# A change to a kernel

A Trainium2 kernel in raw Bass. Each change is traced through the code before it is run; then its result is given, and at the end why.

## The inputs

From the reference program:

~~~python
D_MODEL = 1024
BATCH = 1
SEQ = 1024
DEPTH = 1
RET_HEADS = 4
RET_HEAD_DIM = 128
RET_WIDTH = RET_HEADS * RET_HEAD_DIM
RET_CHUNK = 128
ROPE_BASE = 10000.0
SGU_GROUPS = 4
SGU_GROUP_DIM = 128
SGU_WIDTH = SGU_GROUPS * SGU_GROUP_DIM
SGU_CHUNK = 128
MIX_WIDTH = RET_WIDTH + SGU_WIDTH
PROJ_WIDTH = 4 * RET_WIDTH + 2 * SGU_WIDTH
D_FF = 2816
CONV_WIDTH = 3
EPS = 1e-6
_first_inputs = first_inputs
_narrow_inputs = first_inputs
D_MIX = D_MODEL
CONV_CH = D_MIX // 2
CONV_GROUPS = 8
N_HEADS = 8
HEAD_DIM = 64
ATT_CH = N_HEADS * HEAD_DIM
CONV_WIDTH_2 = 31
GRID_W = 64
MAX_KH = 8
KW = 16
PROJ_OUT = 3 * CONV_CH + 4 * ATT_CH
_first_inputs_2 = second_inputs
_narrow_inputs_2 = second_inputs
SB_HEADS = D_MODEL // (2 * HEAD_DIM)
SWA_HEADS = D_MODEL // (2 * HEAD_DIM)
SWA_KV_HEADS = max(1, SWA_HEADS // 4)
SB_WIDTH = SB_HEADS * HEAD_DIM
SWA_WIDTH = SWA_HEADS * HEAD_DIM
SWA_KV_WIDTH = SWA_KV_HEADS * HEAD_DIM
MIX_WIDTH_3 = SB_WIDTH + SWA_WIDTH
BLOCK = 128
def setup_inputs(seed=0):
    out = dict(first_inputs(seed))
    for name, value in second_inputs(seed + 1).items():
        if name != "x":
            out[name + "_2"] = value
    for name, value in third_inputs(seed + 2).items():
        if name != "x":
            out[name + "_3"] = value
    return out
def setup_inputs(seed=0):
    import zlib
    import numpy as np
    out = dict(_drawn_inputs(seed))
    spreads = {}
    factors = {}
    for name, (base, spread) in spreads.items():
        noise = np.random.default_rng([zlib.crc32(name.encode()), seed]).standard_normal(out[name].shape)
        drawn = base * np.exp(spread * noise) if base else spread * noise
        out[name] = __import__('jax').numpy.asarray(drawn.astype(out[name].dtype))
    for name, factor in factors.items():
        out[name] = (out[name] * factor).astype(out[name].dtype)
    return out
~~~

## The kernel

This version passes the check below. Parts that the changes do not touch are left out, as marked.

~~~python
from contextlib import ExitStack, contextmanager
import concourse.bass as bass
from concourse import mybir
import numpy as np
ALU = mybir.AluOpType
ACT = mybir.ActivationFunctionType
F32 = mybir.dt.float32
F32R = mybir.dt.float32r
BF16 = mybir.dt.bfloat16
AX_X = mybir.AxisListType.X
P = 128
S = 1024
# ... lines 13 to 15 left out
CH = 128
# ... lines 17 to 27 left out
TAPS = 31
PAD = TAPS // 2
GRID_W = 64
ROWS = S // GRID_W
# ... lines 32 to 36 left out
REL_PAD = 2 * GRID_W
# ... lines 38 to 40 left out
BAND = 2 * CH
# ... lines 42 to 44 left out
    at = 0
# ... lines 46 to 56 left out
def shape_constants():
# ... lines 58 to 70 left out
    at = 0
# ... lines 72 to 89 left out
    w = np.arange(GRID_W)
    start = np.clip(w - KW // 2, 0, GRID_W - KW)
# ... lines 92 to 148 left out
    def to(self, name, *at):
        return self._tell(1, name, at)
    def landed(self, name, *at):
        return self._tell(16, name, at)
    def on(self, name, *at):
        value = self.values[(name, *at)] if self.values else 1
        return self.semaphore(name), value
# ... lines 156 to 158 left out
    def wait_ge(self, sem, value):
        if self.passed.get(sem.name, 0) < value:
            self.passed[sem.name] = value
            self.e.wait_ge(sem, value)
B1, MLP1, B2, B3, MLP3 = 0, 32, 98, 136, 162
N_TILES = 228
PAIRS = 4
# ... lines 166 to 175 left out
        first, step = {"a": (0, 2), "b": (1, 2), "z": (8, 1), "pw": (12, 1), "q": (14, 4), "v": (15, 4), "k": (16, 4),
                       "gate": (17, 4)}[name]
# ... lines 178 to 200 left out
class Memory:
    def __init__(self, nc, psum):
        self.nc, self.psum = nc, psum
        self.place = {}
        at = self.at
# ... lines 206 to 229 left out
        self.nq2 = at("na_q2", Z, [P, ROWS, P])
        self.nk = [at(f"na_k{i}", Z + 8192 + 4096 * i, [P, S]) for i in range(2)]
        self.nv, self.ngate = at("na_v", Z + 16384, [P, S]), at("na_gate", Z + 20480, [P, S])
        self.nvtok = at("na_vtok", Z + 24576, [P, 15, P])
        self.nbias = at("na_bias", Z + 32256, [P, REL_H, GRID_W])
        self.nprob = [at(f"na_prob{i}", Z + 36096 + 2048 * i, [P, HALF]) for i in range(2)]
        self.npt = [at(f"na_pt{i}", Z + 40192 + 2048 * i, [P, HALF]) for i in range(2)]
        self.seen = at("na_seen", Z + 44288, [P, GRID_W])
# ... lines 238 to 261 left out
        self.square = at("attn_square", 54752, [P, BAND])
# ... lines 263 to 267 left out
        self.wbias = [at(f"swa_bias{i}", W + 16384 + 2048 * i, [P, 2, BAND]) for i in range(2)]
        self.wprob = [at(f"swa_p{i}", W + at_p, [P, 2, BAND]) for i, at_p in enumerate((24576, 26624, 20480))]
# ... lines 270 to 272 left out
    def at(self, name, offset, shape, dt=F32):
        return self.nc.alloc_sbuf_tensor_at(name, shape, dt, offset=offset)
    def c(self, name, n=P):
        at = CONST_COLS[name]
        return self.common[:, at:at + n]
    def v(self, name, i=0):
        at = VEC[name] + i
# ... lines 280 to 286 left out
def halves():
    return [(h, slice(h * HALF, (h + 1) * HALF)) for h in range(2)]
def key_row(r):
    return min(max(r - KH // 2, 0), ROWS - KH)
# ... lines 291 to 293 left out
        at, end = (NCH - 1 - qb) * CH, S
# ... lines 295 to 301 left out
class TensorProgram:
    def __init__(self, nc, mem, s):
        self.q, self.pe, self.m, self.on, self.to = Queue(nc.tensor), nc.tensor, mem, s.on, s.to
        self.tile, self.n_acc, self.n_wide = 0, 0, 0
        self.emptied = {b: () for b in range(8)}
    def take(self, made, first, n, *emptied):
        for b in range(first, first + n):
            for e in self.emptied[b]:
                self.q.wait_ge(*self.on(*e))
            self.emptied[b] = emptied
        self.m.place[made] = self.m.banks(first, n)
        return self.m.place[made]
    def acc(self, made, *emptied):
        self.n_acc += 1
        return self.take(made, 2 * ((self.n_acc - 1) % 2), 2, *emptied)
    def wide(self, made, *emptied):
        self.n_wide += 1
        return self.take(made, 4 + 2 * ((self.n_wide - 1) % 2), 2, *emptied)
# ... lines 320 to 323 left out
    def gemm(self, out, n_k, w_hi, w_lo, at, src):
        for k in range(n_k):
            for part, (w, low) in enumerate(((w_hi, 0), (w_lo, 0), (w_hi, 1))):
                for half, s in halves():
                    ins = self.pe.matmul(out[:, s], w[:, k, at:at + P], src(k, low)[:, s],
                                         start=(k == 0 and part == 0), stop=(k == n_k - 1 and part == 2))
        return ins
    def project(self, *emptied):
        t = self.tile
        self.q.wait_ge(*self.on("w_lo", t))
        out = self.acc(("proj", t), *emptied)
# ... lines 335 to 367 left out
    def column_mean(self, ones, src, told, *emptied):
        out = self.wide(told, *emptied)
        for half, s in halves():
            self.pe.matmul(out[:, s], self.m.c(ones), src[:, s], start=True, stop=True).then_inc(*self.to(*told, half))
    def transposes(self, out, src, n=NCH, step=CH, first=0):
        for b in range(n):
            at = (first + b) * step
            ins = self.pe.transpose(out[:, b * P:(b + 1) * P], src[:, at:at + P], self.m.c("ident"))
# ... lines 376 to 401 left out
    def retention(self):
        pe, q, m, on, to = self.pe, self.q, self.m, self.on, self.to
# ... lines 404 to 407 left out
        at = REL_PAD
        onehot, rel = spare[0:BUCKETS, at:at + REL_BAND], spare[0:BUCKETS, at + 2 * REL_BAND:at + 2 * REL_BAND + SWA_HEADS]
        pe.matmul(out[0:SWA_HEADS, 0:REL_BAND], rel, onehot, start=True, stop=True).then_inc(*to("pe_band"))
        for h in range(RET_HEADS):
# ... lines 412 to 417 left out
            for n in range(NCH):
                c = slice(n * CH, (n + 1) * CH)
# ... lines 420 to 427 left out
            for n in range(NCH - 1):
                c = slice(n * CH, (n + 1) * CH)
# ... lines 430 to 434 left out
            for n in range(NCH):
                c = slice(n * CH, (n + 1) * CH)
# ... lines 437 to 443 left out
    def gating(self):
        pe, q, m, on, to = self.pe, self.q, self.m, self.on, self.to
        for g in range(SGU_GROUPS):
# ... lines 447 to 461 left out
            for n in range(NCH):
                c = slice(n * CH, (n + 1) * CH)
# ... lines 464 to 476 left out
        pe, q, m, on, to = self.pe, self.q, self.m, self.on, self.to
# ... lines 478 to 503 left out
        q, m, on = self.q, self.m, self.on
# ... lines 505 to 518 left out
    def neighbourhood(self):
        m, q, on, to = self.m, self.q, self.on, self.to
        rows = PAIRS * ROWS
# ... lines 522 to 525 left out
        out = self.take(("pe_nvT", 0, 0), 6, 2, ("act_nvtok", 0, 0))
        self.transposes(out, m.nv, n=8, step=64).then_inc(*to("pe_nvT", 0, 0))
        self.project(("act_gb", 0))
        out = self.take(("pe_nvT", 0, 1), 4, 2, ("act_nvtok", 0, 1))
# ... lines 530 to 536 left out
        for step in range(rows + 2):
            p, r = divmod(step, ROWS)
# ... lines 539 to 548 left out
                self.na_mean(p - 1)
            elif r == 3 and 0 < p < PAIRS:
                self.na_values(p, 1)
            elif r == 13 and p < PAIRS - 1:
                self.na_values(p + 1, 0)
            if p == PAIRS - 1 and r == 9:
                out = self.beside(("pe_cln_mean",), ("dve_cln_cent", 3))
                self.sum_tiles(out, "mean512", [m.y[:, k, :] for k in range(4)], lambda k: ("dve_tap", k, TAPS - 1),
                               "pe_cln_mean")
            elif p == PAIRS - 1 and 11 <= r < 15:
                self.cln_square(r - 11)
        self.run(rest, 16)
        self.na_mean(PAIRS - 1)
        for _ in rest:
            pass
    def cln_square(self, k):
        if k == 0:
            self.cln_var = self.beside(("pe_cln_var",), ("act_cln_rstd", 1))
        self.q.wait_ge(*self.on("act_cln_sq", k))
        for half, s in halves():
            self.pe.matmul(self.cln_var[:, s], self.m.c("mean512"), self.m.c_sq[:, s], start=(k == 0), stop=(k == 3),
                           skip_group_check=True).then_inc(*self.to("pe_cln_var", k, half))
    def beside(self, made, *emptied):
        return self.take(made, 2 * ((self.running + 1 - B2) % 2), 2, *emptied)
    def na_values(self, p, half):
        self.q.wait_ge(*self.on("act_nv", p))
        out = self.beside(("pe_nvT", p, half), ("act_nvtok", p, half))
        self.transposes(out, self.m.nv, n=(8, 7)[half], step=64, first=8 * half).then_inc(*self.to("pe_nvT", p, half))
    def na_mean(self, p):
        self.q.wait_ge(*self.on("act_nsq", p))
        out = self.beside(("pe_nmean", p), ("act_nrstd", p, 1))
        for half, s in halves():
            self.pe.matmul(out[:, s], self.m.c("mean64"), self.m.nsq[p][:, s], start=True, stop=True).then_inc(
                *self.to("pe_nmean", p, half))
    def na_scores(self, step):
        p, r = divmod(step, ROWS)
        m, ks = self.m, key_row(r)
        out = self.take(("pe_nscore", p, r), 4 + r % 2, 1, ("dve_nmax", p, r))
        self.q.wait_ge(*self.on("act_nk", p))
        self.q.wait_ge(*self.on("act_nq", p))
        self.pe.matmul(out, m.nq2[:, r, :], m.nk[p % 2][:, ks * GRID_W:(ks + KH) * GRID_W], start=True,
                       stop=True).then_inc(*self.to("pe_nscore", p, r))
    def na_turn(self, step):
        p, r = divmod(step, ROWS)
        out = self.take(("pe_nturn", p, r), 6, 1, ("act_nturn", p, r))
        self.q.wait_ge(*self.on("dve_nprob", p, r))
        self.transposes(out, self.m.nprob[r % 2], n=4).then_inc(*self.to("pe_nturn", p, r))
# ... lines 596 to 608 stand in the diff
        out = self.take(("pe_pw_mean", n), first, 2, ("act_pw_rstd", n, 1))
        for half, s in halves():
            self.pe.matmul(out[:, s], self.m.c("mean64"), self.m.pw_sq[n % 2][:, s], start=True, stop=True).then_inc(
                *self.to("pe_pw_mean", n, half))
    def pointwise(self):
        q, m, on, to = self.q, self.m, self.on, self.to
        for pair in range(2):
            t = self.tile
            q.wait_ge(*on("w_lo", t))
            out = [self.take(("pw", 2 * pair + j), 4 * pair + 2 * j, 2, ("act_pw_sq", 2 * pair + j)) for j in range(2)]
            w_hi, w_lo = self.weights(t, 2 * P)
            for k in range(4):
                for j in range(2):
                    for part, (w, src) in enumerate(((w_hi, m.c_hi), (w_lo, m.c_hi), (w_hi, m.c_lo))):
                        if part == 0:
                            q.wait_ge(*on("act_c_hi", k))
                        if part == 2:
                            q.wait_ge(*on("dve_c_lo", k))
                        for half, s in halves():
                            ins = self.pe.matmul(out[j][:, s], w[:, k, j * P:(j + 1) * P], src[k][:, s],
                                                 start=(k == 0 and part == 0), stop=(k == 3 and part == 2))
                    if k == 3:
                        ins.then_inc(*to("pw", 2 * pair + j))
                if pair and k < 2:
                    self.pw_mean(k, 2 * k)
            self.tile += 1
    def pw_means(self):
        self.pw_mean(2, 4)
        self.pw_mean(3, 6)
    def means_after_mix2(self):
        q, m, on = self.q, self.m, self.on
        q.wait_ge(*on("dve_n5_acc", KD - 1))
        self.column_mean("mean1024", m.n_acc, ("pe_n5_mean",), ("act_n5_rstd", 1))
        q.wait_ge(*on("dve_l1_acc", KD - 1))
        self.column_mean("mean1024", m.m_acc, ("pe_l1_mean",), ("dve_l1_cent", KD - 1))
        out = self.wide(("pe_l1_var",), ("dve_l1_var", 1))
        self.sum_tiles(out, "mean1024", [(m.m_buf0, m.m_buf1)[k % 2][:] for k in range(KD)], lambda k: ("act_l1_sq", k),
                       "pe_l1_var")
    def kv(self):
        q, m, on, to = self.q, self.m, self.on, self.to
        assert self.n_acc % 2 == 0
        self.project_pair(lambda k: ("act_l1_hi", k), lambda k: ("dve_l1_lo", k), ("act_k2",), ("act_kvt",))
        self.project(("act_svraw", 0))
        q.wait_ge(*on("act_kvt"))
        self.transposes(self.wide(("pe_kvT",), ("act_v2",)), m.kvt).then_inc(*to("pe_kvT"))
        self.project(("act_sk", 0))
        q.wait_ge(*on("act_svraw", 0))
        self.transposes(self.wide(("pe_svtok", 0), ("act_svtok", 0)), m.svraw).then_inc(*to("pe_svtok", 0))
        self.project(("act_sq", 0))
    def background(self, jobs):
        for t, first_bank, emptied in jobs:
            self.running = t
            self.q.wait_ge(*self.on("w_lo", t))
            out = self.take(("proj", t), first_bank, 2, emptied)
# ... lines 663 to 672 left out
    def attention(self):
# ... lines 674 to 677 left out
        for step in range(end):
            p, i = divmod(step, n_chunks)
# ... lines 680 to 695 left out
            if i == VTOK and p < PAIRS - 1:
                self.q.wait_ge(*self.on("act_svraw", p + 1))
                out = self.take(("pe_svtok", p + 1), own, 2, ("act_svtok", p + 1))
# ... lines 699 to 707 left out
        for step in range(2, PAIRS * NCH + OUT):
            if step < PAIRS * NCH:
                self.window_scores(step)
            if step == MEAN:
                self.q.wait_ge(*self.on("dve_sacc", PAIRS - 1, STICK_DONE[-1]))
                out = self.take(("pe_n6_mean",), 2, 2, ("act_n6_rstd", 1))
# ... lines 714 to 726 left out
    def means(self, out, ones, src, told):
        for half, s in halves():
            self.pe.matmul(out[:, s], self.m.c(ones), src[:, s], start=True, stop=True).then_inc(*self.to(told, half))
    def stick_scores(self, step):
        p, i = divmod(step, len(STICK))
        m, (qb, hh, j, n, first, last) = self.m, STICK[i]
        z = self.take(("pe_sz", p, i), 4 + i % 2, 1, ("act_gamma", p, i))
        self.q.wait_ge(*self.on("act_sk", p))
        self.q.wait_ge(*self.on("act_sq", p))
        ins = self.pe.matmul(z[:, 0:n], m.qz[p % 2][:, hh, qb * CH:(qb + 1) * CH], m.sk[p % 2][:, j:j + n],
                             start=True, stop=not first, skip_group_check=True)
# ... lines 738 to 740 left out
    def stick_turn(self, step):
        p, i = divmod(step, len(STICK))
        out = self.take(("pe_sturn", p, i), 6, 1, ("act_sturn", p, i))
        self.q.wait_ge(*self.on("dve_sprob", p, i))
        self.transposes(out, self.m.beta[i % 2], n=STICK[i][3] // CH).then_inc(*self.to("pe_sturn", p, i))
    def stick_out(self, step):
        p, i = divmod(step, len(STICK))
        m, (qb, hh, j, n, first, last) = self.m, STICK[i]
        if qb % 2 == 0 and hh == 0 and first:
            self.s_out = self.take(("pe_sblocks", p, qb // 2), 7, 1, ("dve_sout", p, STICK_DONE[qb // 2]))
        self.q.wait_ge(*self.on("act_svtok", p))
        self.q.wait_ge(*self.on("act_sturn", p, i))
        at = (2 * (qb % 2) + hh) * CH
# ... lines 754 to 758 left out
    def window_scores(self, step):
        p, n = divmod(step, NCH)
        m, lo = self.m, 0 if n else CH
        out = self.take(("pe_wscore", p, n), 4 + n % 2, 1, ("dve_wmax", p, n)).rearrange("p (a c) -> p a c", a=2)
# ... lines 763 to 767 left out
    def window_turn(self, step):
        p, n = divmod(step, NCH)
        out = self.take(("pe_wturn", p, n), (6, 0)[n % 2], 1, ("act_wturn", p, n)).rearrange("p (k a q) -> p k a q", k=2, a=2)
# ... lines 771 to 775 left out
    def window_out(self, step):
        p, n = divmod(step, NCH)
        m = self.m
        out = self.take(("pe_wout", p, n), (7, 1)[n % 2], 1, ("act_wout", p, n))
        self.q.wait_ge(*self.on("act_v2"))
        self.q.wait_ge(*self.on("act_wturn", p, n))
        ks = range(2) if n else range(1, 2)
        for kb in ks:
            ins = self.pe.matmul(out[:, 0:2 * CH], m.v2[:, n - 1 + kb, :], m.wpt[n % 2][:, kb, :, :].rearrange("p a q -> p (a q)"),
                                 start=(kb == ks[0]), stop=(kb == 1))
# ... lines 786 to 809 left out
class ScalarProgram:
    def __init__(self, nc, mem, s):
        self.q, self.act, self.m, self.on, self.to = Queue(nc.scalar), nc.scalar, mem, s.on, s.to
        self.next_split = 0
    def split_up_to(self, t):
        while self.next_split <= min(t, N_TILES - 1):
# ... lines 816 to 819 left out
            self.act.activation(self.m.w_hi[:, n % 2, :], self.m.raw[:, n % 2, :], ACT.Copy).then_inc(*self.to("w_hi", n))
            self.next_split += 1
    def rsqrt(self, src, out, eps, summed, told, loaded=False):
        if not loaded:
            self.act.preload_act_table_set("natural_log_exp_and_others")
        for half, s in halves():
            self.q.wait_ge(*self.on(*summed, half))
            self.act.activation(out[:, s], src[:, s], ACT.Ln, bias=self.m.c(f"eps{eps}", 1)).then_inc(
# ... lines 828 to 851 left out
        m, q, on, to = self.m, self.q, self.on, self.to
# ... lines 853 to 860 left out
    def high_parts(self, norm, buf):
        for k in range(KD):
            self.q.wait_ge(*self.on(f"dve_{norm}_scaled", k))
            self.act.activation(self.m.h_hi[:, k, :], buf[k % 2][:], ACT.Copy).then_inc(*self.to(f"act_{norm}_hi", k))
    def y_high(self, block, last, at, used):
# ... lines 866 to 868 left out
        for k in range(KD):
            self.act.activation(self.m.h_hi[:, k, :], self.m.y[:, k, :], ACT.Copy).then_inc(*self.to("act_y_hi" + block, k))
    def retention(self):
        act, q, m, on, to = self.act, self.q, self.m, self.on, self.to
        self.split_up_to(2)
        for h in range(RET_HEADS):
# ... lines 875 to 878 left out
            act.activation(m.rt[:], m.place["proj", t], ACT.Copy).then_inc(*to("act_rv", h))
            q.wait_ge(*on("pe_rkT", h))
            q.wait_ge(*on("ret_table_loaded", h))
            act.activation(m.rktok[:], m.place["pe_rkT", h], ACT.Copy,
                           scale=m.table[:, 2 * P:2 * P + 1]).then_inc(*to("act_rktok", h))
            q.wait_ge(*on("pe_rvT", h))
            act.activation(m.rvtok[:], m.place["pe_rvT", h], ACT.Copy).then_inc(*to("act_rvtok", h))
# ... lines 886 to 900 left out
    def gelu(self, dst, t, name, g):
        self.q.wait_ge(*self.on("proj", t))
        self.act.activation(dst[:], self.m.place["proj", t], ACT.Gelu).then_inc(*self.to(name, g))
    def gating(self):
        act, q, m, on, to = self.act, self.q, self.m, self.on, self.to
        for g in range(SGU_GROUPS):
# ... lines 907 to 921 left out
            act.activation(m.rvtok[:], m.place["pe_svT", g], ACT.Copy).then_inc(*to("act_gvtok", g))
# ... lines 923 to 926 left out
    def squares(self, n, index, tile, scale=None):
        acc, bufs = (self.m.m_acc, (self.m.m_buf0, self.m.m_buf1)) if n == "n4" else (
            self.m.n_acc, (self.m.n_buf0, self.m.n_buf1))
        dst = acc if index == 0 else bufs[index % 2]
        if index > 2:
            self.q.wait_ge(*self.on(f"dve_{n}_acc", index - 2))
        if scale is None:
            ins = self.act.activation(dst[:], tile, ACT.Square)
        else:
            ins = self.act.activation(dst[:], tile, ACT.Square, scale=scale)
        ins.then_inc(*self.to(f"act_{n}_sq", index))
    def after_mix1(self):
        m, q, on = self.m, self.q, self.on
# ... lines 940 to 949 left out
        act, q, m, on, to = self.act, self.q, self.m, self.on, self.to
# ... lines 951 to 995 left out
                    self.both_squares(k - 1, d)
        self.both_squares(KD - 1, d)
    def both_squares(self, k, d):
        self.q.wait_ge(*self.on("dve_down", d[2 * NGROUP - 2 + k // 4], k % 4))
        self.squares("n3", k, self.m.x[:, k, :])
        self.squares("n4", k, self.m.x[:, k, :], self.m.v("final_norm_g", k))
    def hidden(self, name, c, d):
        q, m, on = self.q, self.m, self.on
        if c >= 2:
            q.wait_ge(*on("down", d[2 * (c // 2) - 1], 3))
        q.wait_ge(*on("dve_m" + name, c))
        self.act.activation(m.act_hi[:, c % 2, :], m.tp[:], ACT.Copy).then_inc(*self.to("act_hid_hi" + name, c))
    def norm4(self):
        act, q, m, on, to = self.act, self.q, self.m, self.on, self.to
        self.split_up_to(B2 + 1)
        self.rsqrt(m.place[("pe_n3_mean",)], m.n_rstd, EPS, ("pe_n3_mean",), ("act_n3_rstd",))
        for half, s in halves():
            q.wait_ge(*on("dve_n4_mean", half))
            act.activation(m.m_rstd[:, s], m.m_rstd[:, s], ACT.Ln, bias=m.c(f"eps{EPS}", 1)).then_inc(*to("act_n4_ln", half))
            q.wait_ge(*on("act_n4_ln", half))
            act.activation(m.m_rstd[:, s], m.m_rstd[:, s], ACT.Exp, scale=-0.5).then_inc(*to("act_n4_rstd", half))
        self.high_parts("n4", (m.m_buf0, m.m_buf1))
    def neighbourhood(self):
        act, q, m, on, to = self.act, self.q, self.m, self.on, self.to
        rows = PAIRS * ROWS
        q.wait_ge(*on("pool_na_zeros"))
        q.wait_ge(*on("dve_na_consts"))
        self.split_up_to(B2 + 2)
        self.na_queries(0)
        self.na_raw_values(0)
        self.split_up_to(B2 + 3)
        self.na_keys(0)
        self.na_values(0, 0)
        self.split_up_to(B2 + 4)
        self.na_values(0, 1)
        self.conv_gate(0)
        self.split_up_to(B2 + 5)
        self.split_up_to(B2 + 6)
        for step in range(rows + 2):
            p, r = divmod(step, ROWS)
            if r == 14 and p < PAIRS - 1:
                self.na_values(p + 1, 0)
            elif r == 4 and 0 < p < PAIRS:
                self.na_values(p, 1)
            elif r == 3 and 0 < p < PAIRS:
                self.rsqrt(m.place["pe_nmean", p - 1], m.nsq[p - 1], EPS, ("pe_nmean", p - 1), ("act_nrstd", p - 1))
            if step < rows:
# ... lines 1043 to 1049 stand in the diff
            if p < PAIRS - 1:
                t = mixer_tile("k", p + 1)
                if r == 1:
                    self.na_keys(p + 1)
                elif r == 2:
                    self.split_up_to(t + 2)
                elif r == 4:
                    self.na_raw_values(p + 1)
                elif r == 5:
                    self.split_up_to(t + 3)
                elif r == 7:
                    self.na_gate(p)
                elif r == 8:
                    self.split_up_to(t + 4)
                elif r == 9:
                    self.conv_gate(p + 1)
                elif r == 10:
                    self.split_up_to(t + 5)
                elif r == 13:
                    self.split_up_to(t + 6)
                elif r == 15:
                    self.na_queries(p + 1)
                    self.split_up_to(t + 7)
            elif p == PAIRS - 1:
                t = mixer_tile("gate", p)
                if r == 1:
                    self.na_gate(p)
                elif r == 2:
                    self.split_up_to(t + 2)
                elif r == 4:
                    self.conv_z(0)
                elif r == 5:
                    self.split_up_to(t + 3)
                elif r == 7:
                    self.conv_z(1)
                elif r == 8:
                    self.split_up_to(t + 4)
                elif 11 <= r < 15:
                    self.cln_square(r - 11)
                elif r == 15:
                    self.rsqrt(m.place[("pe_cln_var",)], m.c_rstd, EPS, ("pe_cln_var", 3), ("act_cln_rstd",))
            elif r == 0:
                self.conv_z(2)
                self.split_up_to(mixer_tile("pw", 0))
        self.na_square(PAIRS - 1)
    def cln_square(self, k):
        if k:
# ... lines 1097 to 1099 left out
    def na_queries(self, p):
        m, t = self.m, mixer_tile("q", p)
        self.q.wait_ge(*self.on("proj", t))
        if p:
            self.q.wait_ge(*self.on("pe_nscore", p - 1, ROWS - 1))
        for a in range(2):
            c = slice(64 * a, 64 * a + 64)
            ins = self.act.activation(m.nq2[c, :, c], m.place["proj", t][c, :].rearrange("p (r w) -> p r w", w=GRID_W),
# ... lines 1108 to 1111 left out
        self.q.wait_ge(*self.on("proj", t))
        if p:
            self.q.wait_ge(*self.on("pe_nvT", p - 1, 1))
        self.act.activation(self.m.nv[:], self.m.place["proj", t], ACT.Identity, bias=self.m.v("b_in_2", 20 + p)).then_inc(
            *self.to("act_nv", p))
    def na_keys(self, p):
        t = mixer_tile("k", p)
        self.q.wait_ge(*self.on("proj", t))
        self.act.activation(self.m.nk[p % 2][:], self.m.place["proj", t], ACT.Identity,
                            bias=self.m.v("b_in_2", 16 + p)).then_inc(*self.to("act_nk", p))
    def na_values(self, p, half):
        m, n = self.m, (8, 7)[half]
        self.q.wait_ge(*self.on("pe_nvT", p, half))
        if p:
            self.q.wait_ge(*self.on("pe_nout", p - 1, (ROWS - KH // 2 - 1, ROWS - 1)[half]))
        self.act.activation(m.nvtok[:, 8 * half:8 * half + n, :].rearrange("p a b -> p (a b)"),
                            m.place["pe_nvT", p, half][:, 0:n * P], ACT.Copy).then_inc(*self.to("act_nvtok", p, half))
    def na_gate(self, p):
        t = mixer_tile("gate", p)
        self.q.wait_ge(*self.on("proj", t))
        if 0 < p < PAIRS - 1:
            self.q.wait_ge(*self.on("dve_ny", p - 1))
        self.act.activation(self.m.gate[p], self.m.place["proj", t], ACT.Silu, bias=self.m.v("b_in_2", 24 + p)).then_inc(
            *self.to("act_ngate", p))
    def conv_gate(self, i):
        t = mixer_tile("b", i)
        self.q.wait_ge(*self.on("proj", t))
        if i:
            self.q.wait_ge(*self.on("dve_tap", i - 1, TAPS - 1))
        self.act.activation(self.m.u[:, PAD:PAD + S], self.m.place["proj", t], ACT.Sigmoid,
                            bias=self.m.v("b_in_2", 4 + i)).then_inc(*self.to("act_gb", i))
    def conv_z(self, i):
        t = mixer_tile("z", i)
        self.q.wait_ge(*self.on("proj", t))
        if i == 1:
            self.q.wait_ge(*self.on("dve_ny", PAIRS - 2))
        self.act.activation(self.m.z[i], self.m.place["proj", t], ACT.Identity, bias=self.m.v("b_in_2", 8 + i)).then_inc(
            *self.to("act_z", i))
    def na_exp(self, step):
        p, r = divmod(step, ROWS)
        pr, st = self.m.nprob[r % 2], self.m.nstat[r % 2]
        self.q.wait_ge(*self.on("dve_nneg", p, r))
        self.act.activation(pr[:], pr[:], ACT.Exp, bias=st[:, 1:2], accum_out=st[:, 2:3]).then_inc(*self.to("act_nexp", p, r))
    def na_turn(self, step):
        p, r = divmod(step, ROWS)
        self.q.wait_ge(*self.on("pe_nturn", p, r))
        if step >= 2:
            self.q.wait_ge(*self.on("pe_nout", *divmod(step - 2, ROWS)))
# ... lines 1160 to 1175 stand in the diff
        def silu(k):
            q.wait_ge(*on("dve_cln_scaled", k))
            act.activation(m.y[:, k, :], m.y[:, k, :], ACT.Silu, bias=m.v("cln_b_2", k)).then_inc(*to("act_cln_silu", k))
        def high(k):
            q.wait_ge(*on("act_cln_silu", k))
            act.activation(m.c_hi[k], m.y[:, k, :], ACT.Copy).then_inc(*to("act_c_hi", k))
        self.rsqrt(m.place["pe_nmean", PAIRS - 1], m.nsq[PAIRS - 1], EPS, ("pe_nmean", PAIRS - 1), ("act_nrstd", PAIRS - 1))
        silu(0)
        high(0)
        silu(1)
        high(1)
        silu(2)
        silu(3)
        self.conv_z(3)
        high(2)
        high(3)
        self.split_up_to(mixer_tile("pw", 1))
        for i in range(4):
            q.wait_ge(*on("act_z", i))
            act.activation(m.z[i], m.z[i], ACT.Silu).then_inc(*to("act_z_silu", i))
    def pointwise(self):
        act, q, m, on, to = self.act, self.q, self.m, self.on, self.to
        def rstd(n):
            if n:
                q.wait_ge(*on("dve_pw_g", n - 1))
            self.rsqrt(m.place["pe_pw_mean", n], m.pw_rstd, EPS, ("pe_pw_mean", n), ("act_pw_rstd", n), loaded=(n > 0))
        def square(n):
            q.wait_ge(*on("pw", n))
            act.activation(m.y[:, n, :], m.place["pw", n], ACT.Identity, bias=m.v("pw_b_2", n)).then_inc(*to("act_pw_p", n))
            if n >= 2:
                q.wait_ge(*on("pe_pw_mean", n - 2, 1))
            act.activation(m.pw_sq[n % 2][:], m.place["pw", n], ACT.Square, bias=m.v("pw_b_2", n)).then_inc(*to("act_pw_sq", n))
        def high(k):
            act.activation(m.h_hi[:, k, :], m.y[:, k, :], ACT.Copy).then_inc(*to("act_y_hi2", k))
        q.wait_ge(*on("dve_ny", PAIRS - 1))
        square(0)
        square(1)
        self.split_up_to(B2 + 30)
        high(4)
        rstd(0)
        rstd(1)
        high(5)
        high(6)
        high(7)
        square(2)
        square(3)
        self.split_up_to(B2 + 31)
# ... lines 1223 to 1231 left out
        act, q, m, on, to = self.act, self.q, self.m, self.on, self.to
# ... lines 1233 to 1254 left out
        act, q, m, on, to = self.act, self.q, self.m, self.on, self.to
# ... lines 1256 to 1263 left out
    def kv(self):
        act, q, m, on, to = self.act, self.q, self.m, self.on, self.to
        self.split_up_to(B3 + 2)
        q.wait_ge(*on("proj", B3))
        for g in range(2):
            for a in range(2):
                ins = act.activation(m.k2[64 * a:64 * a + 64, g, :], m.place["proj", B3][64 * g:64 * g + 64, :], ACT.Copy)
        ins.then_inc(*to("act_k2"))
        q.wait_ge(*on("proj", B3 + 1))
        act.activation(m.kvt[:], m.place["proj", B3 + 1], ACT.Copy).then_inc(*to("act_kvt"))
        self.split_up_to(B3 + 3)
        q.wait_ge(*on("pe_kvT"))
        act.activation(m.v2[:].rearrange("p n d -> p (n d)"), m.place[("pe_kvT",)], ACT.Copy).then_inc(*to("act_v2"))
# ... lines 1277 to 1283 left out
    def stick_values(self, p):
        t = sb_tile("v", p)
        self.q.wait_ge(*self.on("proj", t))
        self.act.activation(self.m.svraw[:, ::-1], self.m.place["proj", t], ACT.Copy).then_inc(*self.to("act_svraw", p))
    def stick_tokens(self, p):
        self.q.wait_ge(*self.on("pe_svtok", p))
        self.act.activation(self.m.svtok[p % 2][:], self.m.place["pe_svtok", p], ACT.Copy).then_inc(*self.to("act_svtok", p))
    def stick_keys(self, p):
        t = sb_tile("k", p)
        self.q.wait_ge(*self.on("proj", t))
        self.act.activation(self.m.sk[p % 2][:, ::-1], self.m.place["proj", t], ACT.Copy).then_inc(*self.to("act_sk", p))
    def queries(self, name, p):
# ... lines 1296 to 1298 left out
        for a in range(2):
            c = slice(64 * a, 64 * a + 64)
            ins = self.act.activation(self.m.qz[p % 2][c, a, :], self.m.place["proj", t][c, :], ACT.Copy, scale=SCALE)
        ins.then_inc(*self.to("act_s" + name if name == "q" else "act_wq", p))
    def attention(self):
        TURN, OUT, MEAN = 2, 3, 12
        act, q, m, on = self.act, self.q, self.m, self.on
        n_chunks = len(STICK)
        end = PAIRS * n_chunks
        for step in range(end):
            p, i = divmod(step, n_chunks)
# ... lines 1310 to 1341 left out
        for step in range(2, PAIRS * NCH + OUT):
# ... lines 1343 to 1358 left out
            elif 23 <= step < 27:
                k = step - 23
                q.wait_ge(*on("dve_n6_scaled", k))
                act.activation(m.h_hi[:, k, :], m.y[:, k, :], ACT.Copy).then_inc(*self.to("act_y_hi3", k))
    def stick_sigmoids(self, step):
        p, i = divmod(step, len(STICK))
        m, n, z = self.m, STICK[i][3], self.m.place["pe_sz", p, i]
        self.q.wait_ge(*self.on("pe_sz", p, i))
        if step >= 2:
            self.q.wait_ge(*self.on("pe_sturn", *divmod(step - 2, len(STICK))))
        self.act.activation(m.beta[i % 2][:, 0:n], z[:, 0:n], ACT.Sigmoid).then_inc(*self.to("act_beta", p, i))
        if step >= 1:
            self.q.wait_ge(*self.on("dve_scol", *divmod(step - 1, len(STICK))))
        self.act.activation(m.left[i % 2][:, 1:n + 1], z[:, 0:n], ACT.Sigmoid, scale=-1.0).then_inc(*self.to("act_gamma", p, i))
    def stick_turn(self, step):
        p, i = divmod(step, len(STICK))
        n = STICK[i][3]
        if step >= 2:
            self.q.wait_ge(*self.on("pe_sout", *divmod(step - 2, len(STICK))))
        self.q.wait_ge(*self.on("pe_sturn", p, i))
        self.act.activation(self.m.spt[i % 2][:, 0:n], self.m.place["pe_sturn", p, i][:, 0:n], ACT.Copy).then_inc(
            *self.to("act_sturn", p, i))
    def window_exp(self, step):
        p, n = divmod(step, NCH)
# ... lines 1383 to 1387 left out
    def window_turn(self, step):
        p, n = divmod(step, NCH)
        first = 0 if n else 1
        src = self.m.place["pe_wturn", p, n].rearrange("p (k a q) -> p k a q", k=2, a=2)
        self.q.wait_ge(*self.on("pe_wturn", p, n))
        if step >= 2:
            self.q.wait_ge(*self.on("pe_wout", *divmod(step - 2, NCH)))
        self.act.activation(self.m.wpt[n % 2][:, first:, :, :], src[:, first:, :, :], ACT.Copy).then_inc(*self.to("act_wturn", p, n))
    def window_out(self, step):
        p, n = divmod(step, NCH)
        group = slice(64 * (p // 2), 64 * (p // 2) + 64)
        self.q.wait_ge(*self.on("pe_wout", p, n))
        for a in range(2):
            ins = self.act.activation(self.m.y[64 * a:64 * a + 64, p + 4, n * CH:(n + 1) * CH],
                                      self.m.place["pe_wout", p, n][group, a * CH:(a + 1) * CH], ACT.Copy)
        ins.then_inc(*self.to("act_wout", p, n))
    def window_norm(self):
        act, q, m, on, to = self.act, self.q, self.m, self.on, self.to
        self.rsqrt(m.place[("pe_n7_mean",)], m.y[:, 0, :], EPS, ("pe_n7_mean",), ("act_n7_rstd",))
        for k in range(4):
            q.wait_ge(*on("dve_n7_scaled", k))
            act.activation(m.h_hi[:, k + 4, :], m.y[:, 1 + k % 2, :], ACT.Copy).then_inc(*to("act_y_hi3", k + 4))
    def after_mix3(self):
        m, q, on = self.m, self.q, self.on
        at = VEC["ln1_b_3"]
        q.wait_ge(*on("dve_y_lo3", KD - 1))
        self.act.activation(m.l2_bias[:], m.vec[:, at:at + KD], ACT.Copy, scale=ALPHA).then_inc(*self.to("act_l2_bias"))
# ... lines 1415 to 1422 left out
        act, q, m, on, to = self.act, self.q, self.m, self.on, self.to
# ... lines 1424 to 1447 left out
        act, q, m, on, to = self.act, self.q, self.m, self.on, self.to
# ... lines 1449 to 1453 left out
class VectorProgram:
    def __init__(self, nc, mem, s):
        self.q, self.dve, self.m, self.on, self.to = Queue(nc.vector), nc.vector, mem, s.on, s.to
# ... lines 1457 to 1467 left out
    def scale(self, dst, src, gain, rstd, told, ready=None):
        cuts = [(0, S)] if ready is None else [(0, HALF), (HALF, S)]
        for half, (lo, hi) in enumerate(cuts):
            s = slice(lo, hi)
            if ready is not None:
                self.q.wait_ge(*self.on(ready, half))
            ins = self.dve.scalar_tensor_tensor(dst[:, s], src[:, s], gain, rstd[:, s], ALU.mult, ALU.mult)
        ins.then_inc(*self.to(*told))
    def low(self, k, src, hi, high, told):
        self.q.wait_ge(*self.on(high, k))
        self.dve.tensor_tensor(self.m.h_lo[:, k, :], src, hi.bitcast(F32), ALU.subtract).then_inc(*self.to(told, k))
# ... lines 1479 to 1512 left out
    def rotary(self, dst, t, name, h):
        dve, q, m, on, to = self.dve, self.q, self.m, self.on, self.to
# ... lines 1515 to 1525 left out
        dve.tensor_tensor(dst[:], acc, m.rot[:, 0, :], ALU.mult).then_inc(*to(name + "_cos", h))
        self.after(name + "_cos", h)
        dve.tensor_tensor(dst[:], dst[:], m.rt[:], ALU.add).then_inc(*to(name, h))
    def retention(self):
        dve, q, m, on, to = self.dve, self.q, self.m, self.on, self.to
# ... lines 1531 to 1579 left out
        dve, q, m, on, to = self.dve, self.q, self.m, self.on, self.to
# ... lines 1581 to 1624 left out
        dve, q, m, on, to = self.dve, self.q, self.m, self.on, self.to
# ... lines 1626 to 1686 left out
        dve, q, m, on, to = self.dve, self.q, self.m, self.on, self.to
# ... lines 1688 to 1699 left out
        dve, m, to = self.dve, self.m, self.to
# ... lines 1701 to 1706 left out
    def neighbourhood(self):
        dve, q, m, on, to = self.dve, self.q, self.m, self.on, self.to
        at = VEC["b_in_2"] + 12
# ... lines 1710 to 1722 left out
        for step in range(PAIRS * ROWS):
            p, r = divmod(step, ROWS)
            if r == 0:
                q.wait_ge(*on("na_bias_loaded", p))
                dve.tensor_tensor(m.nbias[:], m.nbias[:], m.seen[:].unsqueeze(1).broadcast_to([P, REL_H, GRID_W]),
# ... lines 1728 to 1783 left out
    def taps(self, i, first, last):
        dve, m = self.dve, self.m
        for j in range(first, min(last, TAPS)):
            w, src, out = m.v("dw_w_2", i * TAPS + j), m.u[:, j:j + S], m.y[:, i, :]
            if j == 0:
                self.after("dve_u", i)
                ins = dve.tensor_scalar(out, src, w, m.v("dw_b_2", i), ALU.mult, ALU.add)
            else:
                self.after("dve_tap", i, j - 1)
                ins = dve.scalar_tensor_tensor(out, src, w, out, ALU.mult, ALU.add)
            ins.then_inc(*self.to("dve_tap", i, j))
    def na_max(self, step):
        p, r = divmod(step, ROWS)
# ... lines 1797 to 1799 left out
        if step >= 2:
            self.q.wait_ge(*self.on("pe_nturn", *divmod(step - 2, ROWS)))
# ... lines 1802 to 1806 left out
    def na_probabilities(self, step):
        p, r = divmod(step, ROWS)
# ... lines 1809 to 1821 left out
        q, m, on = self.q, self.m, self.on
# ... lines 1823 to 1837 left out
        dve, q, m, on, to = self.dve, self.q, self.m, self.on, self.to
# ... lines 1839 to 1862 left out
        dve, q, m, on, to = self.dve, self.q, self.m, self.on, self.to
# ... lines 1864 to 1886 left out
        dve, q, m, on, to = self.dve, self.q, self.m, self.on, self.to
# ... lines 1888 to 1896 left out
    def attention(self):
        OUT, NORM = 4, 1
        dve, q, m, on, to = self.dve, self.q, self.m, self.on, self.to
# ... lines 1900 to 1905 left out
        for step in range(end):
            p, i = divmod(step, n_chunks)
# ... lines 1908 to 1923 left out
        for step in range(PAIRS * NCH + OUT):
# ... lines 1925 to 1947 left out
    def stick_weights(self, step):
        p, i = divmod(step, len(STICK))
        qb, hh, j, n, first, last = STICK[i]
        dve, q, m, on, to = self.dve, self.q, self.m, self.on, self.to
        left, beta = m.left[i % 2], m.beta[i % 2]
        if step >= 2:
            self.after("dve_sprob", *divmod(step - 2, len(STICK)))
# ... lines 1955 to 1965 left out
    def stick_done(self, step):
        p, i = divmod(step, len(STICK))
# ... lines 1968 to 1970 left out
        src = m.place["pe_sblocks", p, n].rearrange("p (b h q) -> p b h q", b=2, h=2)
        self.q.wait_ge(*self.on("pe_sout", p, i))
        for a in range(2):
            c = slice(64 * a, 64 * a + 64)
            ins = self.dve.tensor_copy(m.y[c, p, n * BAND:(n + 1) * BAND].rearrange("p (b q) -> p b q", b=2), src[c, :, a, :])
        ins.then_inc(*self.to("dve_sout", p, i))
    def stick_squares(self, step):
        p, i = divmod(step, len(STICK))
# ... lines 1979 to 1981 left out
        s = slice(n * BAND, (n + 1) * BAND)
# ... lines 1983 to 1997 left out
    def window_max(self, step):
        p, n = divmod(step, NCH)
        dve, q, m, on, to = self.dve, self.q, self.m, self.on, self.to
# ... lines 2001 to 2005 left out
        if step >= 3:
            q.wait_ge(*on("pe_wturn", *divmod(step - 3, NCH)))
# ... lines 2008 to 2015 left out
    def window_probabilities(self, step):
        p, n = divmod(step, NCH)
        dve, q, m, on, to = self.dve, self.q, self.m, self.on, self.to
# ... lines 2019 to 2027 left out
    def window_squares(self, step):
        p, n = divmod(step, NCH)
        if n % 2 == 0:
            return
        m, s = self.m, slice((n - 1) * CH, (n + 1) * CH)
# ... lines 2033 to 2047 left out
        dve, q, m, on, to = self.dve, self.q, self.m, self.on, self.to
# ... lines 2049 to 2061 left out
        dve, m, to = self.dve, self.m, self.to
# ... lines 2063 to 2075 left out
        dve, q, m, on, to = self.dve, self.q, self.m, self.on, self.to
# ... lines 2077 to 2115 left out
class SyncProgram:
    def __init__(self, nc, mem, s, t):
        self.nc, self.q, self.sp, self.m, self.t = nc, Queue(nc.sync), nc.sync, mem, t
        self.on, self.to, self.landed = s.on, s.to, s.landed
# ... lines 2120 to 2128 left out
        sp, q, m, t, on, landed = self.sp, self.q, self.m, self.t, self.on, self.landed
# ... lines 2130 to 2161 left out
    def biases(self):
        sp, q, m, t, on, landed = self.sp, self.q, self.m, self.t, self.on, self.landed
# ... lines 2164 to 2167 left out
        off = GRID_W - KW
        sp.dma_start(padded[:, off:off + REL_W], t["rpb"]).then_inc(*landed("rpb_loaded"))
        at = REL_PAD
# ... lines 2171 to 2192 left out
    def bias_copies(self, pair):
        sp, t, landed = self.sp, self.t, self.landed
        rows = t["rel_rows"].rearrange("(h r) w -> h (r w)", r=REL_H)
        for h in (2 * pair, 2 * pair + 1):
            sp.dma_start(t["rel_copies"][h:h + 1, :].rearrange("h (q n) -> (h q) n", q=GRID_W),
                         rows[h:h + 1, :].broadcast_to([GRID_W, REL_H * REL_PAD])).then_inc(*landed("rel_copied", h))
            sp.dma_start(t["band_copies"][h:h + 1, :].rearrange("h (q n) -> (h q) n", q=CH),
                         t["band_rows"][h:h + 1, :].broadcast_to([CH, REL_BAND])).then_inc(*landed("band_copied", h))
    def neighbourhood(self):
        sp, q, m, t, on, landed = self.sp, self.q, self.m, self.t, self.on, self.landed
# ... lines 2203 to 2205 left out
        for p in range(PAIRS):
            if p:
                q.wait_ge(*on("dve_nmax", p - 1, ROWS - 1))
            for a in range(2):
                one = t["rel_copies"][2 * p + a:2 * p + a + 1, :]
                src = bass.AP(tensor=one.tensor, offset=one.offset + GRID_W - 1,
                              ap=[[REL_H * REL_PAD - 1, GRID_W], [REL_PAD, REL_H], [1, GRID_W]])
                told = ("na_bias_loaded", p) if a else ("na_bias_loaded", p, 0)
                sp.dma_start(m.nbias[64 * a:64 * a + 64, :, :], src).then_inc(*landed(*told))
            self.load_up_to(mixer_tile("k", p + 1) + 8 if p < PAIRS - 1 else B2 + 31)
    def sliding_window(self):
        sp, q, m, t, on, landed = self.sp, self.q, self.m, self.t, self.on, self.landed
# ... lines 2218 to 2220 left out
        for p in range(PAIRS):
# ... lines 2222 to 2226 left out
            src = bass.AP(tensor=one.tensor, offset=one.offset + CH - 1,
                          ap=[[REL_BAND - 1, CH], [CH * REL_BAND, 2], [1, BAND]])
            sp.dma_start(m.wbias[p % 2][:], src).then_inc(*landed(f"swa_bias{p % 2}_loaded", p))
# ... lines 2230 to 2235 left out
        psum = ctx.enter_context(nc.psum_tensor("psum", [P, 8, HALF], F32))
# ... lines 2237 to 2284 left out
def kernel(**inputs):
# ... lines 2286 to 2308 left out
    def build(counts, last_turn):
# ... lines 2310 to 2312 left out
        for name, shape in (("rel_rows", (NA_HEADS * REL_H, REL_PAD)), ("band_rows", (SWA_HEADS, REL_BAND)),
                            ("rel_copies", (NA_HEADS, GRID_W * REL_H * REL_PAD)),
# ... lines 2315 to 2321 left out
~~~

## The check

Each version is built for the chip and then run in the instruction-level simulator with its race detector on. The run must end, and the outputs must be finite and agree with the reference within bounds. A version can fail by a data race, a semaphore race, a deadlock, NaN or inf, wrong values, a read of memory that it has not written, or a refusal by the build. The simulator fills memory that was never written with NaN and refuses most reads of bytes that still belong to an earlier tile.

## Change 1, to the kernel above

~~~diff
--- before.py
+++ after.py
@@ -596,13 +596,16 @@
     def na_out(self, step):
         p, r = divmod(step, ROWS)
         m, ks = self.m, key_row(r)
-        if r % 4 == 0:
-            self.n_out = self.take(("pe_nout", p, r // 4), 7, 1, ("act_nout", p, r // 4))
+        if r % 8 == 0:
+            self.n_out = self.take(("pe_nout", p, r // 8), 7, 1, ("act_nout", p, r // 8))
         self.q.wait_ge(*self.on("act_nturn", p, r))
         self.q.wait_ge(*self.on("act_nvtok", p, 0 if ks + 6 < 8 else 1))
+        at = (r % 8) * GRID_W
         for b in range(4):
-            ins = self.pe.matmul(self.n_out[:, (r % 4) * P:(r % 4 + 1) * P], m.nvtok[:, ks + 2 * b, :],
-                                 m.npt[r % 2][:, b * P:(b + 1) * P], start=(b == 0), stop=(b == 3))
+            for a in range(2):
+                c = slice(64 * a, 64 * a + 64)
+                ins = self.pe.matmul(self.n_out[c, at:at + GRID_W], m.nvtok[:, ks + 2 * b, c],
+                                     m.npt[r % 2][:, b * P + 64 * a:b * P + 64 * a + 64], start=(b == 0), stop=(b == 3))
         ins.then_inc(*self.to("pe_nout", p, r))
     def pw_mean(self, n, first):
         self.q.wait_ge(*self.on("act_pw_sq", n))
@@ -1043,7 +1046,7 @@
                 self.na_exp(step)
             if 1 <= step <= rows:
                 self.na_turn(step - 1)
-            if step >= 2 and (step - 2) % 4 == 3:
+            if step >= 2 and (step - 2) % 8 == 7:
                 self.na_out(step - 2)
             if r == 2 and 0 < p < PAIRS:
                 self.na_square(p - 1)
@@ -1160,16 +1163,11 @@
         self.act.activation(self.m.npt[r % 2][:], self.m.place["pe_nturn", p, r], ACT.Copy).then_inc(*self.to("act_nturn", p, r))
     def na_out(self, step):
         p, r = divmod(step, ROWS)
-        o = self.m.place["pe_nout", p, r // 4]
         self.q.wait_ge(*self.on("pe_nout", p, r))
-        for a in range(2):
-            c = slice(64 * a, 64 * a + 64)
-            dst = self.m.y[c, p + 4, (r - 3) * 64:(r + 1) * 64].rearrange("p (r w) -> p r w", w=64)
-            src = o[c, :].rearrange("p (r q) -> p r q", q=P)[:, :, c]
-            ins = self.act.activation(dst, src, ACT.Copy)
-        ins.then_inc(*self.to("act_nout", p, r // 4))
+        self.act.activation(self.m.y[:, p + 4, (r - 7) * GRID_W:(r + 1) * GRID_W], self.m.place["pe_nout", p, r // 8],
+                            ACT.Copy).then_inc(*self.to("act_nout", p, r // 8))
     def na_square(self, p):
-        self.q.wait_ge(*self.on("act_nout", p, 3))
+        self.q.wait_ge(*self.on("act_nout", p, 1))
         self.act.activation(self.m.nsq[p], self.m.y[:, p + 4, :], ACT.Square).then_inc(*self.to("act_nsq", p))
     def conv_norm(self):
         act, q, m, on, to = self.act, self.q, self.m, self.on, self.to
~~~

### Trace

1. The diff, hunk by hunk.
- PE `na_out`: `take` of bank 7 goes from every 4 rows to every 8, keyed `r // 8`. Four matmuls [128 × 128 columns] become eight, each with output partitions `c` (64 of them), 64 columns at `at`, weights `nvtok[:, ks + 2*b, c]`, moving `npt` slice of 64. The increment stays on `ins`, the last matmul.
- ACT `neighbourhood`: `na_out` fires at `(step - 2) % 8 == 7`.
- ACT `na_out`: two half-partition copies become one [128, 512] copy to `y[:, p + 4, (r-7)*64:(r+1)*64]`, told `act_nout, p, r // 8`.
- ACT `na_square`: waits on `("act_nout", p, 1)` instead of index 3.

2. Does the new product hold the same numbers? `nq2[c, :, c]` is filled per head `a`, so a score's partitions are (a, w). After the transpose, `npt` columns are `b*P + 64*a + w`. The old result had all 128 channels against all 128 (a, w), and ACT picked `o[c, r, c]`: channels of head a against queries of head a. The new matmul takes channels `c` as weight columns and columns `b*P + 64*a .. +64` as moving operand, hence exactly the kept diagonal blocks. The contraction remains 128 tokens per b over four b. The numbers match.

3. Columns. r=0: at=0; r=3: 192; r=7: 448..512; r=8: 0 again. Eight rows × 64 × 4 B = 2048 B, one full bank. The largest end is 512 fp32, so no instruction crosses a bank. For r=7 ACT writes y columns 0..512; for r=15, (15-7)*64 = 512..1024. The layout inside the bank is row-major by r then w, which equals y's token order. The bank place has 512 columns, as `na_scores` uses a one-bank place unsliced for 8*64 keys. Source and destination both are [128, 512].

4. Do the interleaved start flags destroy a sum? For row r the order is (b0,a0 start), (b0,a1 start), (b1,a0), (b1,a1), up to (b3,a1). Both groups are open in bank 7 together. The Trainium skill's PSUM page says a first matmul clears bits over the bank times the 32-partition quadrants written, and that groups in different quadrants of one bank are independent. Head a=0 writes partitions 0..63, quadrants 0 and 1; a=1 writes 64..127, quadrants 2 and 3. The a=1 start therefore leaves the a=0 bits set, and (b1,a0) accumulates.
The bits of earlier rows in the bank are cleared at row r+1's start, but the data is kept, and those rows' sums are complete. Row 7's starts leave columns 0..447 intact. With all eight rows done, every one of 128 × 512 elements has been written by 2 × 8 groups, so the single wide ACT read touches nothing unwritten.

5. Could the group check object to two open groups in one bank? No `skip_group_check` is given here, while `cln_square` and `stick_scores` give it. How that check treats partitions is not shown. `gemm` opens two groups at once without it, but those are in different banks, so it does not settle the point. This remains the main uncertainty, without a printed line that makes it a refusal.

6. Operand legality. Output starts at partition 0 or 64 with M=64: the TensorE page allows column positions 0/32/64/96 taken from the output's start partition. Weights and moving operand both span partitions 0..127, so the row position is 0 for all. Different column tiles may write one bank on disjoint partitions at the same time; there are no differing row tiles here. `nvtok` and `npt` default to F32 in `at`, the same types as before.

7. Is the single increment enough? `ins` is (b3,a1). Does (b3,a0) finish before it? The TensorE page states that MATMULs start and complete in program order, concurrent tiles included, and that one increment on the last tile is sound. ACT's wait on `pe_nout, p, r` thus covers both halves, and so does the wait in ACT `na_turn` on `pe_nout` of step-2 before `npt[r % 2]` is overwritten.

8. Bank 7 reuse. `take` at p=0, r=0 waits on the previous user, `act_nvtok` (0,0), recorded by the take of banks 6-7. At r=8 it waits for `act_nout, 0, 0`; at p=1, r=0 for `act_nout, 0, 1`; and so on. With two increments per p, the counts are 1, 2, 3, .. 8. The next phase's `pointwise` takes bank 7 and waits for `act_nout, 3, 1`, which ACT produces. Rows 1..7 never write while ACT reads, since ACT reads only after row 7.

9. A cycle? The calls on lines 539-548 are left out; with the ACT schedule, row 8's output belongs to step 10. ACT at step 9 runs `na_exp(9)`, `na_turn(8)`, `na_out(7)`. It needs scores of row 9, the turn of row 8 and `pe_nout` 7, none of which depends on row 8's output. PE row 8 output then waits on `act_nout` 0 and proceeds. This is the old pattern of rows 3 and 4, occurring half as often. Rows 4 and 12 now lack a wait on `act_nout`, yet none is needed because those rows write new columns of a held bank.

10. Loop ends. `range(rows + 2)` is 0..65; step 65 gives step-2 = 63, 63 % 8 = 7, so p=3, r=15 is copied before the trailing `na_square(3)`. For p=0, its last copy is at step 17 and `na_square(0)` at step 18 (r=2). The ACT wait for `act_nout, p, 1` has value 2p+2 and its increment is earlier on the same queue. No self-wait arises.

11. `nvtok` overwrites: ACT `na_values(p+1, 0)` waits for `pe_nout, p, 11`. Row 11 has ks=7, blocks 7..13; row 12 onward has ks=8, blocks 8..14, outside 0..7. The second half waits on row 15. Each count now covers all eight matmuls of its row, so both overwrites stay guarded.

12. Other users of `act_nout`: the printed ones are all converted. DVE's lines 1809-1821 and 1823-1837 are left out; normalisation there can rest on `act_nrstd`, which follows `act_nsq`, which follows index 1. A leftover index 3 cannot be read from the page.

13. Weighing: values, bits, bank bytes, waits and loop ends agree. The riskiest new access is the pair of interleaved accumulation groups in bank 7, closed by `c = slice(64 * a, 64 * a + 64)` putting them in separate quadrants. The residual risk is the group check or an unseen waiter. The forecast is that the version passes.

Verdict before the run: it passes the check (chance of passing: 80 in 100).

### Result

The version passed the check. It also gave the right result on a Trainium2 chip.

## Why change 1 passed

A near version failed with a data race:

~~~text
PsumBankConflict: PSUM bank conflict (core 0): PE WRITE(psum) and the earlier Activation READ(psum) both use PSUM bank 7, partitions 0-31, and nothing orders them: the earlier instruction is Activation instruction #367 and engine PE is only synchronized with Activation instructions through #366.
Prior Instruction I-15660 : ACT Activation wait:S[pe_nout]>=4 out=[dt.float32@y_57_set+4096:[[8192, 128], [1, 256]]] in=[dt.float32@psum_set+3584:[[4096, 128], [1, 256]], 0, 1, 0] func=ActivationFunctionType.Copy  update:S[act_nout]++1
[cut]
~~~

From that version to this one:

~~~diff
--- before.py
+++ after.py
@@ -597,19 +597,13 @@
         p, r = divmod(step, ROWS)
         m, ks = self.m, key_row(r)
-        if r % 4 == 0:
-            n = (p * ROWS + r) // 4
-            if n == 0:
-                self.n_bank = self.take(("pe_nouts",), 7, 1)
-            elif n > 1:
-                self.q.wait_ge(*self.on("act_nout", *divmod(n - 2, 4)))
-            if n == PAIRS * 4 - 1:
-                self.emptied[7] = (("act_nout", p, 2), ("act_nout", p, 3))
-            self.n_out = self.m.place["pe_nout", p, r // 4] = self.n_bank[:, n % 2 * BAND:(n % 2 + 1) * BAND]
+        if r % 8 == 0:
+            self.n_out = self.take(("pe_nout", p, r // 8), 7, 1, ("act_nout", p, r // 8))
         self.q.wait_ge(*self.on("act_nturn", p, r))
         self.q.wait_ge(*self.on("act_nvtok", p, 0 if ks + 6 < 8 else 1))
+        at = (r % 8) * GRID_W
         for b in range(4):
             for a in range(2):
                 c = slice(64 * a, 64 * a + 64)
-                ins = self.pe.matmul(self.n_out[c, (r % 4) * GRID_W:(r % 4 + 1) * GRID_W], m.nvtok[:, ks + 2 * b, c],
+                ins = self.pe.matmul(self.n_out[c, at:at + GRID_W], m.nvtok[:, ks + 2 * b, c],
                                      m.npt[r % 2][:, b * P + 64 * a:b * P + 64 * a + 64], start=(b == 0), stop=(b == 3))
         ins.then_inc(*self.to("pe_nout", p, r))
@@ -1053,5 +1047,5 @@
             if 1 <= step <= rows:
                 self.na_turn(step - 1)
-            if step >= 2 and (step - 2) % 4 == 3:
+            if step >= 2 and (step - 2) % 8 == 7:
                 self.na_out(step - 2)
             if r == 2 and 0 < p < PAIRS:
@@ -1171,8 +1165,8 @@
         p, r = divmod(step, ROWS)
         self.q.wait_ge(*self.on("pe_nout", p, r))
-        self.act.activation(self.m.y[:, p + 4, (r - 3) * GRID_W:(r + 1) * GRID_W], self.m.place["pe_nout", p, r // 4],
-                            ACT.Copy).then_inc(*self.to("act_nout", p, r // 4))
+        self.act.activation(self.m.y[:, p + 4, (r - 7) * GRID_W:(r + 1) * GRID_W], self.m.place["pe_nout", p, r // 8],
+                            ACT.Copy).then_inc(*self.to("act_nout", p, r // 8))
     def na_square(self, p):
-        self.q.wait_ge(*self.on("act_nout", p, 3))
+        self.q.wait_ge(*self.on("act_nout", p, 1))
         self.act.activation(self.m.nsq[p], self.m.y[:, p + 4, :], ACT.Square).then_inc(*self.to("act_nsq", p))
     def conv_norm(self):
~~~

The fragile point is bank 7, which PE fills row by row while ACT copies finished rows out. The Trainium skill's PSUM page sets the rule: two engines must not touch one bank and quadrant at once, even at disjoint columns. The printed lines keep it. `if r % 8 == 0:` takes the bank with `("act_nout", p, r // 8)` as its release, so the next group's first row waits for the ACT copy. ACT copies only when `(step - 2) % 8 == 7`, after waiting for the last row's `pe_nout`. A group of 8 rows × 64 columns × 4 B fills exactly 2048 B.

The near version split the bank into two 256-column halves and waited only on `divmod(n - 2, 4)`, and only for `n > 1`. Group n could thus be written while ACT still read group n - 1 in the other half. The message shows an ACT Copy with `wait:S[pe_nout]>=4` reading 256 columns at 3584 = 7 × 512, so it is group 0. PE was synchronized only through ACT #366, one short of #367. The PE write is likely row 4, group 1, since `n == 1` has no wait; the message does not name it.

The two heads' interleaved accumulation groups are separate and also sound: partitions 0–63 and 64–127 are different quadrants, and the PSUM page calls such groups independent.

The trace in hindsight. Step 8 decided it: `take` at r=8 waits for `act_nout, 0, 0`, and "ACT reads only after row 7". Step 9 rightly finds that rows 4 and 12 need no wait, but its reason, that they "write new columns of a held bank", is not enough: the near version's group 1 also wrote new columns of bank 7 and raced. The reason that holds is step 8's, that no ACT copy falls inside a group of eight rows. Step 9 also shows that no cycle arises. Recounted: 2048 B, copies at steps 17 and 65, `act_nout` values up to 8, and rows 11 and 12 using key rows 7 and 8. Step 13 named the interleaved groups as riskiest, where the near version failed on bank sharing between engines. The pass settles step 5's doubt about the group check and step 12's about a leftover index 3. Step 9 leaned on the left-out PE loop lines 539-548 for where row outputs fall.

To carry over. When a change regroups how PE fills a PSUM bank and ACT drains it, check that every write to the bank waits for the last read of any column in the same bank and quadrant, not just of the columns it reuses.
